# A change to a kernel

A Trainium2 kernel in Tile. Each change is traced through the code before it is run; then its result is given, and at the end why.

## The inputs

From the reference program:

~~~python
D_MODEL = 1024
BATCH = 1
SEQ = 128
DEPTH = 1
DEC_BATCH = 1
DEC_SEQ = 512
PAST_LEN = 256
GRID_W = 64
HEAD_DIM = 64
MIX_A = D_MODEL // 2
MIX_B = D_MODEL // 4
MIX_C = D_MODEL - MIX_A - MIX_B
N_HEADS_A = MIX_A // (2 * HEAD_DIM)
KEY_DIM_B = HEAD_DIM
VAL_DIM_B = HEAD_DIM
N_HEADS_B = MIX_B // VAL_DIM_B
N_HEADS_C = MIX_C // HEAD_DIM
N_KV_C = N_HEADS_C // 2
GQA_GROUP = N_HEADS_C // N_KV_C
D_FF = 4 * D_MODEL
Q_BLOCK = 128
CHUNK = 64
ROPE_THETA = 10000.0
ROPE_AXIS_PAIRS = HEAD_DIM // 4
ALPHA = (2 * DEPTH) ** 0.25
BETA = (8 * DEPTH) ** -0.25
LN_EPS = 1e-6
RMS_EPS = 1e-6
F_MIN = 1e-6
PROJ_SIZES = (MIX_A, MIX_A, MIX_A,
              N_HEADS_B * KEY_DIM_B, N_HEADS_B * KEY_DIM_B,
              N_HEADS_B * KEY_DIM_B,
              N_HEADS_B * VAL_DIM_B, N_HEADS_B * VAL_DIM_B,
              MIX_C, N_KV_C * HEAD_DIM, N_KV_C * HEAD_DIM)
N_IN = sum(PROJ_SIZES)
kernel_name = 'hybrid_diffusion_diffattn_hgrn2_gqa_step'
~~~

## The kernel

This version passes the check below. Parts that the changes do not touch are left out, as marked.

~~~python
import itertools
import math
from contextlib import ExitStack
import numpy as np
import concourse.bass as bass
import concourse.tile as tile
from concourse import mybir
from concourse._compat import with_exitstack
F32 = mybir.dt.float32
F32R = mybir.dt.float32r
U8 = mybir.dt.uint8
AF = mybir.ActivationFunctionType
ALU = mybir.AluOpType
AX = mybir.AxisListType
PSUM = bass.MemoryType.PSUM
P = 128
D = 1024
NK = D // P
NTOK = 640
NT = NTOK // P
# ... lines 21 to 24 left out
HD = 64
NHA = 4
NHB = 4
DFF = 4 * D
NF = DFF // P
HALF = NTOK // 2
ALPHA = 2.0 ** 0.25
# ... lines 32 to 38 left out
CH = 64
# ... lines 40 to 44 left out
NWS = 5
NWR = 2
WPOS = (0, 1, 3, 5)
COL_QA, COL_KA, COL_VA = 0, 512, 1024
COL_QB, COL_FF, COL_FB, COL_IB = 1536, 1792, 2048, 2304
COL_C = 2816
# ... lines 51 to 53 left out
def hybrid_layer_kernel(ctx: ExitStack, tc: tile.TileContext, T):
    nc = tc.nc
    V, A, G, PE = nc.vector, nc.scalar, nc.gpsimd, nc.tensor
    A.preload_act_table_set("natural_log_exp_and_others")
    const = ctx.enter_context(tc.tile_pool(name="const", bufs=1))
    right = ctx.enter_context(ExitStack())
    wp = right.enter_context(tc.tile_pool(name="wp", bufs=NWS, side="right"))
# ... lines 61 to 63 left out
    ident = ctile("ident", [P, P])
    sel = ctile("sel", [P, 2 * P], F32R)
    grows = ctile("grows", [P, D], F32R)
    eps = ctile("eps", [P, 1])
# ... lines 68 to 72 left out
    def split(hi, lo, src):
        A.copy(hi, src)
        V.tensor_tensor(lo, src, f32(hi), op=ALU.subtract)
    def wslots(name, src, cols, kper, row0=0, nslot=None, swap=False, pool=wp):
        n = sum(w for _, w in cols)
        nslot = nslot or NK // kper
        out = []
        for s in range(nslot):
            raw = pool.tile([P, kper * n], F32, tag="wr", name=f"{name}_r{s}", bufs=NWR)
            lo = pool.tile([P, kper * n], F32R, tag="wl", name=f"{name}_l{s}", bufs=NWS)
            hi = pool.tile([P, kper * n], F32R, tag="wh", name=f"{name}_h{s}", bufs=NWS)
            lv = lo.rearrange("p (k n) -> p k n", n=n)
            rv = raw.rearrange("p (k n) -> p k n", n=n)
            off = 0
            r0 = row0 + s * kper * P
            for c0, w in cols:
                nc.sync.dma_start(
                    rv[:, :, off : off + w],
                    src[r0 : r0 + kper * P, c0 : c0 + w].rearrange("(k p) n -> p k n", p=P),
                )
                off += w
            hv = hi.rearrange("p (k n) -> p k n", n=n)
            if swap:
                for k in range(kper):
                    h_, l_ = (v[:, k, 0:256].rearrange("p (h d c) -> p d h c", d=2, h=2) for v in (hv, lv))
                    split(h_, l_, rv[:, k, 0:256].rearrange("p (d h c) -> p d h c", d=2, h=2))
                if n > 256:
                    split(hv[:, :, 256:n], lv[:, :, 256:n], rv[:, :, 256:n])
            else:
                split(hi, lo, raw)
            for k in range(kper):
                out.append((hv[:, k, :], lv[:, k, :]))
        return out
    def mm3(ps, s, m, start, stop):
        PE.matmul(ps, s[0], m[0], start=start, stop=False)
        PE.matmul(ps, s[0], m[1], start=False, stop=False)
        PE.matmul(ps, s[1], m[0], start=False, stop=stop)
# ... lines 110 to 112 left out
    def ada_rows(r, ps, parts, bias=None):
# ... lines 114 to 137 left out
    NXT, NMISC, NADA = 1, 1, 1
    pp = startps.enter_context(tc.tile_pool(name="startps", bufs=1, space=PSUM, reuse_waits="tile"))
    with ExitStack() as sctx:
        sp = sctx.enter_context(tc.tile_pool(name="startsb", bufs=1, reuse_waits="tile"))
# ... lines 142 to 164 left out
        def ada_load(j):
            parts = []
            for s in range(2):
                raw = sp.tile([P, 4, 2, P], F32, tag="adar0", name=f"adaw{j}_{s}", bufs=12)
# ... lines 169 to 187 left out
        acc = [pp.tile([P, 512], F32, tag=f"acc{i}", name=f"acc{i}") for i in range(5)]
# ... lines 189 to 199 left out
        with tc.manual_schedule(engines={mybir.EngineType.PE}):
            for j in range(NK):
# ... lines 202 to 227 left out
                pm = pp.tile([P, 512], F32, tag="misc", name=f"psm{j}", bufs=NMISC)
# ... lines 229 to 243 left out
    p1 = big.enter_context(tc.tile_pool(name="p1", bufs=1, reuse_waits="tile"))
# ... lines 245 to 255 left out
    for i, kind in enumerate("bbq"):
        dst = b_tile(i) if kind == "b" else p1t("u4", [P, NTOK], name="b_q0")
        for sl, ps in ((slice(0, 384), acc[i][:, 0:384]), (slice(384, NTOK), acc[3 + i // 2][:, i % 2 * 256 : i % 2 * 256 + 256])):
# ... lines 259 to 267 left out
    pps = big.enter_context(tc.tile_pool(name="p1ps", bufs=2, space=PSUM, reuse_waits="tile"))
# ... lines 269 to 323 left out
        A.activation(t, t, AF.Exp, scale=-1.0)
        A.activation(t, t, AF.Ln, bias=one)
        A.activation(t, t, AF.Exp, scale=-1.0)
# ... lines 327 to 338 left out
        ps = ps_mm(f"ps{name}{a}")
# ... lines 340 to 354 left out
        V.tensor_tensor(q, q, t, op=ALU.mult)
    def tok_gemm(name, c0, dst, eng):
        wk = wslots(f"w{name}", T["w_in"], ((c0, 256),), 4)
# ... lines 358 to 372 left out
    for st in sts:
# ... lines 374 to 378 left out
    def b_scores(h):
# ... lines 380 to 382 left out
        src = bq[h // 2][(h % 2) * HD : (h % 2 + 1) * HD, :]
# ... lines 384 to 388 left out
        st = sts[h % 2]
# ... lines 390 to 399 left out
        V.tensor_tensor(qhat, qhat, q, op=ALU.mult)
        khts = []
        for p0, npair in GROUPS:
# ... lines 403 to 414 left out
            pt = ps_o(f"pskht{h}{p0}")
# ... lines 416 to 420 left out
            def blocks(dst, kt, qt, w, first, rows_=slice(0, P)):
                for i in range(n // w):
                    o = i * w % P
                    tc_ = slice(i * w, (i + 1) * w)
                    c0 = i * w // P * CH + i * w % CH
# ... lines 426 to 466 left out
    def b_state(h, parts):
        hc, att, qhat, dec, st, stn, khts = parts
# ... lines 469 to 488 left out
    def b_out(h, parts):
        hc, att, qhat, dec, st, stn, khts = parts
# ... lines 491 to 493 left out
        with tc.manual_schedule(engines={mybir.EngineType.PE}):
# ... lines 495 to 503 left out
    def b_final():
# ... lines 505 to 507 left out
        g1 = gb.rearrange("p t v -> p (t v)")
# ... lines 509 to 512 left out
        A.activation(ss, ss, AF.Ln, scale=1.0 / HD, bias=eps)
        A.activation(ss, ss, AF.Exp, scale=-0.5)
# ... lines 515 to 518 left out
        V.tensor_tensor(sq, sq, g1, op=ALU.mult)
        V.tensor_tensor(o1, o1, sq, op=ALU.mult)
        for i in range(2):
            pt = ps_s(f"psbt{i}")
# ... lines 523 to 534 left out
        V.tensor_tensor(dst, dst, tmp, op=ALU.add)
# ... lines 536 to 543 left out
        g.src = (ck, cv)
# ... lines 545 to 549 left out
        for dst, src in zip((g.ck, g.cv), g.src):
# ... lines 551 to 564 left out
        for lo, n, srcs in ((0, NLAT, [z[:, g.kcol : g.kcol + P] for z in g.z[1:]]),
                            (NLAT, NPAST, [g.ck[:, 0, :], g.ck[:, 1, :]])):
# ... lines 567 to 573 left out
    def queries(g, pairs):
        if not hasattr(g, "q"):
            g.q = {}
        for j, (col, ms) in enumerate(pairs):
# ... lines 578 to 580 left out
            for hf, (tag, m) in enumerate(ms):
                qd = p1t(g.qtags[tag], [P, NLAT], F32R, name=f"q{g.name}{tag}")
                ql = p1t(g.ltags[tag], [P, NLAT], F32R, name=f"ql{g.name}{tag}")
                src = pq[hf * HD : (hf + 1) * HD, :]
# ... lines 585 to 601 left out
        ps = ps_s(f"pss{name}")
        qs = slice((t - 1) * P, t * P)
        for lo, n in ((0, 512), (512, 256)):
# ... lines 605 to 611 left out
    def transpose_p(pr, name):
        tags = ("u4", "u5", "a_vh", "a_vl") if name[0] == "C" else ("u4", "u5")
        pT = p1t(tags[next(pt_count) % len(tags)], [P, NKC, P], name=f"pT{name}")
        for s in range(2):
            pt = ps_o(f"pst{name}{s}")
            for c in range(3):
                PE.transpose(pt[:, c * P : (c + 1) * P], pr[:, (3 * s + c) * P : (3 * s + c + 1) * P], ident)
            dst = pT[:, 3 * s : 3 * s + 3, :].rearrange("p c t -> p (c t)")
            if s:
                V.tensor_copy(dst, pt[:, 0:384])
            else:
                A.copy(dst, pt[:, 0:384])
        return pT
    def av(po, g, pT, c0, n):
        for c in range(NKC):
            PE.matmul(po, pT[:, c, :], vals(g, c, c0, n), start=(c == 0), stop=(c == NKC - 1))
    pt_count = itertools.count()
    p_count = itertools.count()
    def a_gemm(h):
# ... lines 631 to 633 left out
        wk = wslots(f"wa{h}", T["w_in"], [(c + h * P, P) for c in (COL_QA, COL_KA, COL_VA)], 2)
        def tile_(t):
            ps = ps_mm(f"psA{h}{t}")
            for k in range(NK):
                mm3(ps[:, 0:384], xcols(k, t * P, P), wk[k], k == 0, k == NK - 1)
            if t == 0:
                z = z_tile(g, t)
                A.copy(z[:, 0:384], ps[:, 0:384])
                nc.gpsimd.dma_start(T["new_a_k"][:, h * P : (h + 1) * P], z[:, P : 2 * P])
                nc.gpsimd.dma_start(T["new_a_v"][:, h * P : (h + 1) * P], z[:, 2 * P : 3 * P])
            else:
                z = z_tile(g, t)
                rope(z[:, 0:256], ps[:, 0:256], z[:, 256:512], t - 1, 4)
                A.copy(z[:, 256:384], ps[:, 256:384])
            g.z.append(z)
        g.tiles = [lambda t=t: tile_(t) for t in range(NT)]
# ... lines 650 to 653 left out
    def a_norm(g, h):
        A.activation(g.ss, g.ss, AF.Ln, scale=1.0 / P, bias=epsA)
        A.activation(g.ss, g.ss, AF.Exp, scale=-0.5)
        for lo, hi in ((0, 1), (1, NT)):
            po = ps_o(f"psao{h}{lo}")
            for t in range(lo, hi):
                V.tensor_scalar(g.o[:, t, :], g.o[:, t, :], g.ss[:, t : t + 1], None, op0=ALU.mult)
                PE.transpose(po[:, (t - lo) * P : (t - lo + 1) * P], g.o[:, t, :], ident)
            A.mul(mixed[:, blk[h], lo * P : hi * P], po[:, 0 : (hi - lo) * P], subc)
    def a_ctx(g, h):
        ps = ps_s(f"pscs{h}").rearrange("p (m k) -> p m k", m=2)
        for m in range(2):
            r = slice(m * HD, (m + 1) * HD)
# ... lines 667 to 671 left out
        for m in range(2):
            A.activation(pr[:, m * P : (m + 1) * P], ps[:, m, 0:P], AF.Exp, bias=nm[:, m : m + 1],
                         accum_out=sm[:, m : m + 1])
        V.reciprocal(sm, sm)
        V.tensor_tensor(sm, sm, cvec, op=ALU.mult)
        V.tensor_scalar(pr[:, P : 2 * P], pr[:, P : 2 * P], sm[:, 1:2], None, op0=ALU.mult)
        V.scalar_tensor_tensor(pr[:, 0:P], pr[:, 0:P], sm[:, 0:1], pr[:, P : 2 * P], op0=ALU.mult, op1=ALU.add)
        pt = ps_o(f"psct{h}")
        PE.transpose(pt[:, 0:P], pr[:, 0:P], ident)
        A.copy(pr[:, 2 * P : 3 * P], pt[:, 0:P])
# ... lines 682 to 685 left out
    def a_prep(g, h):
        queries(g, [(0, ((2 * (h % 2), 0), (2 * (h % 2) + 1, 1)))])
        keys(g)
        g.o = p1t(("ao", "ao2")[h % 2], [P, NT, P], name=f"ao{h}")
        g.ss = p1t("ass", [P, NT], bufs=2, name=f"ass{h}")
        g.rs = {}
    def a_unit(g, h, t):
        nm = f"A{h}{t}"
        def s1():
# ... lines 695 to 699 left out
            V.scalar_tensor_tensor(pr[0], pr[1], rs[:, 2:3], pr[0], op0=ALU.mult, op1=ALU.add)
            g.rs[t] = rs
            return pr[0]
        def s3(pT):
# ... lines 704 to 707 left out
            if t == NT - 1:
                a_norm(g, h)
        return s1, s3, nm
    def pipeline(units, pre, post):
        prs, pts = {}, {}
        for n in range(len(units) + 2):
            for f in pre.get(n, ()):
                f()
            if n < len(units):
                prs[n] = units[n][0]()
            m = n - 1
            if 0 <= m < len(units):
                pts[m] = transpose_p(prs.pop(m), units[m][2])
            m = n - 2
            if 0 <= m < len(units):
                units[m][1](pts.pop(m))
            for f in post.get(n, ()):
                f()
    def c_gemm():
# ... lines 727 to 729 left out
        wk = wslots("wc", T["w_in"], ((COL_C, 512),), 2)
        def tile_(t):
            ps = ps_mm(f"psC{t}")
            for k in range(NK):
                mm3(ps, xcols(k, t * P, P), wk[k], k == 0, k == NK - 1)
# ... lines 735 to 737 left out
            V.tensor_reduce(ss, sq.rearrange("p (g v) -> p g v", v=HD), axis=AX.X, op=ALU.add)
            A.activation(ss, ss, AF.Ln, scale=1.0 / HD, bias=eps)
            A.activation(ss, ss, AF.Exp, scale=-0.5)
# ... lines 741 to 749 left out
            for lo, n, gg in ((0, 4, qng), (256, 2, kng)):
                zz = zn[:, lo : lo + n * HD].rearrange("p (g v) -> p g v", v=HD)
                V.tensor_tensor(zz, zz, gg.rearrange("p (o v) -> p o v", o=1).to_broadcast([P, n, HD]), op=ALU.mult)
            if t == 0:
                A.copy(z[:, 384:512], ps[:, 384:512])
                nc.gpsimd.dma_start(T["new_c_k"], z[:, 256:384])
                nc.gpsimd.dma_start(T["new_c_v"], z[:, 384:512])
            else:
                rt = p1t("tmp", [P, GMAX], bufs=3, name=f"rt{t}")
                rope(z[:, 0:384], zn, rt, t - 1, 6)
                A.copy(z[:, 384:512], ps[:, 384:512])
            g.z.append(z)
        g.tiles = [lambda t=t: tile_(t) for t in range(NT)]
        return g
    def c_ctx(g):
        ps = ps_s("psccs").rearrange("p (n k) -> p n k", n=2)
        for j in range(4):
            n = j // 2
            r = slice(n * HD, (n + 1) * HD)
# ... lines 769 to 773 left out
        for j in range(4):
            A.activation(pr[:, j * P : (j + 1) * P], ps[:, j // 2, (j % 2) * P : (j % 2 + 1) * P], AF.Exp, bias=nm[:, j : j + 1],
# ... lines 776 to 779 left out
        pt = ps_o("pscct")
        for j in range(4):
            PE.transpose(pt[:, j * P : (j + 1) * P], pr[:, j * P : (j + 1) * P], ident)
        A.copy(pr, pt)
        po = ps_o("pscco")
        for j in range(4):
            v0 = g.vcol + (j // 2) * HD
            r = slice(j % 2 * HD, (j % 2 + 1) * HD)
            PE.matmul(po[r, j // 2 * P : (j // 2 + 1) * P], g.z[0][:, v0 : v0 + HD], pr[:, j * P : (j + 1) * P],
                      start=True, stop=True)
        A.copy(mixed[:, 6:8, 0:P], po[:, 0:256].rearrange("p (i n) -> p i n", i=2))
    def c_ctx_qk(g):
# ... lines 792 to 794 left out
        for i, c in enumerate((0, P, 256)):
            PE.transpose(pc[:, i * P : (i + 1) * P], g.z[0][:, c : c + P], ident)
        A.copy(g.cqk[:, 2, :], pc[:, 256:384])
        A.mul(g.cqk[0:HD, 0, :], pc[0:HD, 0:P], QSCALE)
        A.mul(g.cqk[0:HD, 1, :], pc[HD:P, 0:P], QSCALE)
        A.mul(cq[HD:P, 0, :], pc[0:HD, P : 2 * P], QSCALE)
        A.mul(cq[HD:P, 1, :], pc[HD:P, P : 2 * P], QSCALE)
# ... lines 802 to 805 left out
    def c_unit(g, t, j):
        nm = f"C{t}{j}"
        def s1():
# ... lines 809 to 813 left out
        def s3(pT):
# ... lines 815 to 820 left out
            for c in range(NKC):
                v = vals(g, c, n * HD, HD)
                for r, w in ((slice(0, HD), g.pT), (slice(HD, P), pT)):
                    PE.matmul(g.po[r, n * P : (n + 1) * P], v, w[:, c, :], start=(c == 0), stop=(c == NKC - 1))
            if j == 3:
                A.copy(mixed[:, 6:8, t * P : (t + 1) * P], g.po[:, 0:256].rearrange("p (i n) -> p i n", i=2))
        return s1, s3, nm
    brow = const.tile([P, 2 * P], F32, tag="brow", name="brow")
    G.memset(brow, 0.0)
    def ada_part(c0, ps, r, bias=None):
        parts = []
        for s, tag in enumerate(("wh", "wl")):
            raw = wp.tile([P, 4, 256], F32, tag=tag, name=f"wad{c0}_{s}", bufs=NWS)
            nc.sync.dma_start(raw, T["w_ada"][s * 512 : (s + 1) * 512, c0 : c0 + 256].rearrange("(k p) n -> p k n", p=P))
            parts += [raw[:, k, :] for k in range(4)]
        ada_rows(r, ps, parts, bias)
    def ada_cols(c0, dst, k0, bias, r):
        pm = ps_mm(f"psada{c0}")
        ada_part(c0, pm, r)
        pm = pm[:, 256:260]
        for i in range(2):
            PE.matmul(pm[:, 2 * i : 2 * i + 2], r[:, i * P : (i + 1) * P], selc, start=True, stop=True)
        for i in range(2):
            V.tensor_scalar(dst[:, k0 + i, :], pm[:, 2 * i : 2 * i + 2], colc[:, bias + k0 + i : bias + k0 + i + 1], None, op0=ALU.add)
    def gate_part(c0, getps, r, i, parts=None, ps=None):
        for p in (0, 16):
            nc.gpsimd.dma_start(brow[p : p + 2, :], T["b_ada"][:, c0 : c0 + 256].to_broadcast([2, 256]))
        if parts is None:
            ada_part(c0, getps(f"psadag{c0}"), r, brow)
        else:
            ada_rows(r, ps, parts, brow)
        g = grows[:, i * 256 : (i + 1) * 256]
        A.copy(g, r)
        V.scalar_tensor_tensor(g, f32(g), lows, r, op0=ALU.mult, op1=ALU.add)
    gr, parts, tok, wks = {}, {}, {}, {}
    def scores(h):
        parts[h] = b_scores(h)
    def load(name):
        if name == "q1":
            wks[name] = wslots("wq1", T["w_in"], ((COL_QB + P, P),), 8)
        elif name == "fb2":
            wks[name] = wslots("wfb2", T["w_in"], ((COL_FF + P, P), (COL_FB + P, P)), 4, swap=True)
        elif name == "ib":
            tok[name] = tok_gemm("ib", COL_IB, ib, A.copy)
        elif name == "gb":
            tok[name] = tok_gemm("gb", COL_IB + 256, gb, A.copy)
        else:
            gr[0] = a_gemm(0)
    def start(h):
        gr[h] = a_gemm(h) if h < NHA else c_gemm()
    def tiles(h, *ts):
        for t in ts:
# ... lines 873 to 886 left out
    def ada(i, tag):
        r = p1t(tag, [P, 2 * P], name=f"ada{i}")
        if i < 8:
            c, dst, bias = ((3, sh2, 21), (4, sc2, 29))[i // 4]
            ada_cols(c * D + i % 4 * 256, dst, i % 4 * 2, bias, r)
        else:
            gate_part(2 * D + i % 4 * 256, ps_mm, r, i % 4)
    gates(0)
    load("ib")
# ... lines 896 to 899 left out
    load("fb2")
# ... lines 901 to 907 left out
    load("q1")
    b_state(0, parts[0])
    gates(2)
    scores(1)
    load("gb")
# ... lines 913 to 916 left out
    b_out(0, parts[0])
    tok["gb"](4)
    b_state(1, parts[1])
# ... lines 920 to 923 left out
    b_out(1, parts[1])
# ... lines 925 to 928 left out
    load("a0")
# ... lines 930 to 934 left out
    b_state(2, parts[2])
# ... lines 936 to 939 left out
    b_state(3, parts[3])
    lam_()
    gr[0].tiles[4]()
    b_out(2, parts[2])
    prep(0)
    prep_ctx(0)
    nu = NT - 1
    units = [None] * (NHA * nu + 4 * nu)
    pre, post = {}, {}
    for h in range(NHA):
        for t in range(1, NT):
            n = h * nu + t - 1
            pre.setdefault(n, []).append(lambda n=n, h=h, t=t: units.__setitem__(n, a_unit(gr[h], h, t)))
    def put(n, *fs):
        post.setdefault(n, []).extend(fs)
    put(0, lambda: b_out(3, parts[3]))
# ... lines 956 to 973 left out
    put(8, lambda: start(3))
    put(8, lambda: tiles(3, 0))
    put(8, lambda: tiles(3, 1))
    put(9, lambda: tiles(3, 2))
    put(9, lambda: tiles(3, 3))
    put(10, lambda: tiles(3, 4))
    put(10, lambda: prep(3))
    put(10, lambda: prep_ctx(3))
    put(13, lambda: start(4))
    put(13, lambda: tiles(4, 0))
    put(13, lambda: tiles(4, 1))
    put(13, lambda: tiles(4, 2))
    put(13, lambda: tiles(4, 3))
    put(13, lambda: tiles(4, 4))
    put(14, lambda: prep(4))
    put(16, lambda: queries(gr[NHA], [(P, ((2, 1), (3, 1)))]))
    put(18, lambda: prep_ctx(4))
    put(19, lambda: ada(11, "b_k0"))
    put(20, lambda: ada(8, "b_k0"))
    for t in range(1, NT):
        for j in range(4):
            n = NHA * nu + (t - 1) * 4 + j
            pre.setdefault(n, []).append(lambda n=n, t=t, j=j: units.__setitem__(n, c_unit(gr[NHA], t, j)))
    pipeline(units, pre, post)
    a2 = ctile("a2", [P, NK, 2])
    b2 = ctile("b2", [P, NK, 2])
    for v in range(2):
        V.tensor_tensor(a2[:, :, v], sc2[:, :, v], colc[:, 0:8], op=ALU.mult)
        V.tensor_tensor(b2[:, :, v], sc2[:, :, v], colc[:, 8:16], op=ALU.mult)
# ... lines 1003 to 1012 stand in the diff
            split(mparts[lo][0][:, k], mparts[lo][1][:, k], mixed[:, blk[k], lo : lo + n])
    def mcols(k, t):
        h, l = mparts[0 if t < 3 else 384]
        c = t % 3 * P
        return (h[:, k, c : c + P], l[:, k, c : c + P])
    big.close()
    xnp = ctx.enter_context(tc.tile_pool(name="xnp", bufs=1, reuse_waits="tile"))
    xn = xnp.tile([P, NT, D], F32, tag="xn", name="xn")
# ... lines 1021 to 1027 stand in the diff
    psums = ctx.enter_context(ExitStack())
    fps = [psums.enter_context(tc.tile_pool(name="outps", bufs=8, space=PSUM, reuse_waits="tile"))]
# ... lines 1030 to 1049 stand in the diff
        return out
    def small(tag, shape, name, bufs=2):
        return rowp.tile(shape, F32, tag=tag, name=name, bufs=bufs)
    def residual(t, n, ps, grow, alpha):
        sl = slice(n * 512, (n + 1) * 512)
        g = grow[1 if t == 0 else 0]
        tmp = small("t2k", [P, 512], f"rt{alpha}{t}{n}", 3)
        V.tensor_tensor(tmp, ps, g, op=ALU.mult)
        if alpha is None:
            V.tensor_tensor(xn[:, t, sl], xn[:, t, sl], tmp, op=ALU.add)
        else:
            V.scalar_tensor_tensor(xn[:, t, sl], xn[:, t, sl], alpha, tmp, op0=ALU.mult, op1=ALU.add)
    stats = {}
    def half_stats(t, n, tagn):
        if n == 0:
            stats[t] = rowp.tile([P, 2, 6], F32, tag=f"bs{t}", name=f"bs{tagn}{t}")
        V.bn_stats(stats[t][:, n, :], xn[:, t, n * 512 : (n + 1) * 512])
    def mean_rstd(t, tagn):
        mv = small("mv", [P, 3], f"mv{tagn}{t}")
        V.bn_aggr(mv[:, 0:2], stats[t])
        A.activation(mv[:, 1:2], mv[:, 1:2], AF.Ln, bias=eps)
# ... lines 1071 to 1131 stand in the diff
            r = get(f"{nm}{q}")
# ... lines 1133 to 1296 stand in the diff
    l1 = [[hp.tile([P, NTOK], F32, tag=f"hid{NF - 8 + 2 * i + q}", name=f"{nm}{q}")[:, 0:512] for q in range(2)]
          for i, nm in enumerate(("ln1_g", "ln1_b"))]
    def alpha_rows():
        for i, nm in enumerate(("ln1_g", "ln1_b")):
            for q in range(2):
                nc.gpsimd.dma_start(l1[i][q], T[nm][:, q * 512 : (q + 1) * 512].to_broadcast([P, 512]))
                A.mul(l1[i][q], l1[i][q], ALPHA)
        for t in range(NT):
            for q in range(2):
                sl = slice(q * 512, (q + 1) * 512)
                V.tensor_tensor(xn[:, t, sl], xn[:, t, sl], l1[0][q], op=ALU.mult)
                V.tensor_tensor(xn[:, t, sl], xn[:, t, sl], l1[1][q], op=ALU.add)
        for i in range(NF - 8, NF - 4):
# ... lines 1310 to 1319 stand in the diff
                nc.sync.dma_start(raw, T["w_ff2"][i * P : (i + 2) * P, n * 512 : (n + 1) * 512].rearrange("(k p) n -> p k n", p=P))
                wk = [ep.tile([P, 2, 512], F32R, tag=f"w{p}{w % NWS}", name=f"wg{n}_{i}{p}") for p in "hl"]
                split(*wk, raw)
            if n == 0 and i in parked:
                nc.sync.dma_start(hid[i], parked[i])
            g = next(gs)
            hh, hl = (ep.tile([P, NTOK], F32R, tag=f"g{p}{g % 8}", name=f"g{p}{n}{i}") for p in "hl")
            split(hh, hl, hid[i])
            if n == 0 and m == 9:
                alpha_rows()
            wall.append([p[:, i % 2] for p in wk])
            hall.append((hh, hl))
            if m < last:
# ... lines 1333 to 1339 stand in the diff
        for t in range(NT):
            ts_ = slice(t * P, (t + 1) * P)
            for m in range(last, NF):
                mm3(acc[t], (hall[m][0][:, ts_], hall[m][1][:, ts_]), wall[m], False, m == NF - 1)
            residual(t, n, acc[t], g2r, None)
            half_stats(t, n, "b")
            if n == 1:
                nmu, rstd = mean_rstd(t, "b")
                for q in range(2):
                    sl = slice(q * 512, (q + 1) * 512)
                    V.scalar_tensor_tensor(xn[:, t, sl], xn[:, t, sl], nmu, l2[0][q], op0=ALU.add, op1=ALU.mult)
                for q in range(2):
                    sl = slice(q * 512, (q + 1) * 512)
                    V.scalar_tensor_tensor(xn[:, t, sl], xn[:, t, sl], rstd, l2[1][q], op0=ALU.mult, op1=ALU.add)
                    dst = T["y_prompt"] if t == 0 else T["y_sample"][(t - 1) * P : t * P, :]
                    nc.sync.dma_start(dst[:, sl], xn[:, t, sl])
_SHAPES = {
    "x_prompt": (128, 1024), "x_sample": (512, 1024),
    "cache_a_k": (256, 512), "cache_a_v": (256, 512), "cache_c_k": (256, 128), "cache_c_v": (256, 128),
    "state_b_fwd": (4, 64, 64), "state_b_bwd": (4, 64, 64), "c": (8, 128), "c_ctx": (8, 128),
    "w_ada": (1024, 6144), "b_ada": (1, 6144), "w_in": (1024, 3328), "w_out": (1024, 1024),
    "lam_q1": (1, 64), "lam_k1": (1, 64), "lam_q2": (1, 64), "lam_k2": (1, 64), "subln_g": (1, 128),
    "lb_logits_fwd": (4, 64), "lb_logits_bwd": (4, 64), "gnorm_g": (1, 64), "qnorm_g": (1, 64),
    "knorm_g": (1, 64), "ln1_g": (1, 1024), "ln1_b": (1, 1024), "ln2_g": (1, 1024), "ln2_b": (1, 1024),
    "w_ff1": (1024, 4096), "w_ff2": (4096, 1024),
}
_OUTS = [
    ("y_prompt", (128, 1024), (1, 128, 1024)), ("y_sample", (512, 1024), (1, 512, 1024)),
    ("new_a_k", (128, 512), (1, 1, 128, 4, 2, 64)), ("new_a_v", (128, 512), (1, 1, 128, 4, 128)),
    ("new_c_k", (128, 128), (1, 1, 128, 2, 64)), ("new_c_v", (128, 128), (1, 1, 128, 2, 64)),
    ("new_state_fwd", (4, 64, 64), (1, 1, 4, 64, 64)), ("new_state_bwd", (4, 64, 64), (1, 1, 4, 64, 64)),
]
def _constants():
# ... lines 1373 to 1387 left out
    scanm = np.ones((P, NTOK), f)
# ... lines 1389 to 1391 left out
def kernel(**inputs):
# ... lines 1393 to 1396 left out
    def add(name, a):
# ... lines 1398 to 1400 left out
    for name, shape in _SHAPES.items():
        add(name, np.asarray(inputs[name]).reshape(shape))
    add("b_ada8", np.asarray(inputs["b_ada"]).reshape(48, 128))
    add("ln1_g8", np.asarray(inputs["ln1_g"]).reshape(8, 128))
    add("ln1_b8", np.asarray(inputs["ln1_b"]).reshape(8, 128))
    for name, a in _constants().items():
        add(name, a)
    for name, shape, _ in _OUTS:
# ... lines 1409 to 1412 left out
    return tuple(r.results[0][f"out_{name}"].reshape(full) for name, _, full in _OUTS)
~~~

## The check

Each version is built for the chip and then run in the instruction-level simulator with its race detector on. The run must end, and the outputs must be finite and agree with the reference within bounds. A version can fail by a data race, a semaphore race, a deadlock, NaN or inf, wrong values, a read of memory that it has not written, or a refusal by the build. The simulator fills memory that was never written with NaN and refuses most reads of bytes that still belong to an earlier tile. Tile gives a tile its slot at its first write; tiles of one tag take their slots in the order in which the code first writes them, while other ready work may be reordered; a deadlock over slots is found when the kernel is built.

## Change 1, to the kernel above

~~~diff
--- before.py
+++ after.py
@@ -1003,10 +1003,14 @@
     V.tensor_tensor(b2, b2, sh2, op=ALU.add)
     right.close()
     out = ExitStack()
-    wop = out.enter_context(tc.tile_pool(name="wop", bufs=NWS, side="right", reuse_waits="tile"))
-    mparts = {}
+    wop = out.enter_context(tc.tile_pool(name="wop", bufs=1, side="right", reuse_waits="tile"))
+    wo_raw = wop.tile([P, 2, 1024], F32, tag="wr", name="wo_raw")
+    for i in (3, 0, 1, 2, 4):
+        wop.tile([P, 2, 1024], F32R, tag=f"w{i}", name=f"wo_{i}")
+    mparts, mpool = {}, {}
     for i, (lo, n) in enumerate(((384, 256), (0, 384))):
         mp = out.enter_context(tc.tile_pool(name=f"mxp{i}", bufs=1, side="right", reuse_waits="tile"))
+        mpool[lo] = mp
         mparts[lo] = [mp.tile([P, NK, n], F32R, tag=f"mx{p}", name=f"mx{p}{lo}") for p in "hl"]
     for lo, n in ((0, 384), (384, 256)):
         for k in range(NK):
@@ -1021,7 +1025,7 @@
     for t in range(NT):
         nc.gpsimd.dma_start(xn[:, t, :], T["x_prompt"] if t == 0 else T["x_sample"][(t - 1) * P : t * P, :])
     rowp = ctx.enter_context(tc.tile_pool(name="rowp", bufs=1, reuse_waits="tile"))
-    stp = ctx.enter_context(tc.tile_pool(name="stp", bufs=2, reuse_waits="tile"))
+    stp = ctx.enter_context(tc.tile_pool(name="stp", bufs=1, reuse_waits="tile"))
     dram = ctx.enter_context(tc.tile_pool(name="hdram", bufs=1, space=bass.MemoryType.DRAM))
     stens = ctx.enter_context(ExitStack())
     sps = stens.enter_context(tc.tile_pool(name="stens", bufs=1, reuse_waits="tile"))
@@ -1030,20 +1034,17 @@
     def ps_f(name):
         return fps[0].tile([P, 512], F32, tag="f", name=name)
     sums = {}
-    def parts(pool, *names):
+    def parts(*names):
         for n in names:
-            sums[n] = [pool.tile([P, 4, HALF], F32R, tag=f"{n}{p}", name=f"{n}{p}") for p in "hl"]
-    parts(sps, "a11", "a12", "s2", "s1", "a22")
-    rawp = ExitStack()
-    raws = rawp.enter_context(tc.tile_pool(name="quads", bufs=1, reuse_waits="tile"))
-    raws = {(i, j): raws.tile([P, 4, HALF], F32, tag=f"q{i}{j}", name=f"q{i}{j}") for i in range(2) for j in range(2)}
-    def st_tile(name):
-        return stp.tile([P, 2, NTOK], F32, tag="st", name=name)
-    def gate_rows(name, n):
+            t = sps.tile([P, 2, 4, HALF], F32R, tag=n, name=n)
+            sums[n] = [t[:, 0], t[:, 1]]
+    rawp = stens.enter_context(tc.tile_pool(name="quads", bufs=1, reuse_waits="tile"))
+    raws = {(i, j): rawp.tile([P, 4, HALF], F32, tag=f"q{i}{j}", name=f"q{i}{j}") for j in range(2) for i in range(2)}
+    def gate_rows(name, n, pss=None):
         out = []
         for v in range(2):
             row = rowp.tile([P, 512], F32, tag=f"row{v}", name=f"{name}{n}{v}")
-            pm = ps_f(f"psab{name}{n}{v}")
+            pm = pss[v] if pss else ps_f(f"psab{name}{n}{v}")
             PE.matmul(pm, sel[:, v * P : (v + 1) * P], grows[:, n * 512 : (n + 1) * 512], start=True, stop=True)
             A.copy(row, pm)
             out.append(row)
@@ -1071,61 +1072,140 @@
         A.activation(mv[:, 1:2], mv[:, 1:2], AF.Exp, scale=-0.5)
         V.tensor_scalar(mv[:, 2:3], mv[:, 0:1], -1.0, None, op0=ALU.mult)
         return mv[:, 2:3], mv[:, 1:2]
-    def normalize(t):
-        nmu, rstd = mean_rstd(t, "a")
-        V.tensor_tensor(nmu, nmu, rstd, op=ALU.mult)
-        A.activation(xn[:, t, :], xn[:, t, :], AF.Identity, scale=rstd, bias=nmu)
-    def to_h2(t):
-        v = 1 if t == 0 else 0
-        parts = ((0, 64, 0, 256), (64, 64, 1, 0)) if t == 2 else ((0, P, t // 3, t * P - t // 3 * HALF),)
+    def norm_stats(t):
+        mv = small("mv", [P, 3], f"mva{t}")
+        V.bn_aggr(mv[:, 0:2], stats[t])
+        V.tensor_scalar(mv[:, 2:3], mv[:, 0:1], -1.0, None, op0=ALU.mult)
+        return mv
+    def normalize(t, mv):
+        A.activation(mv[:, 1:2], mv[:, 1:2], AF.Ln, bias=eps)
+        A.activation(mv[:, 1:2], mv[:, 1:2], AF.Exp, scale=-0.5)
+        A.mul(mv[:, 2:3], mv[:, 2:3], mv[:, 1:2])
+        A.activation(xn[:, t, :], xn[:, t, :], AF.Identity, scale=mv[:, 1:2], bias=mv[:, 2:3])
+    pst = {}
+    def turn(t):
         for q in range(2):
-            pt = ps_f(f"psh{t}{q}")
+            pst[t, q] = ps_f(f"psh{t}{q}")
             for k in range(4):
                 kk = q * 4 + k
-                PE.transpose(pt[:, k * P : (k + 1) * P], xn[:, t, kk * P : (kk + 1) * P], ident)
+                PE.transpose(pst[t, q][:, k * P : (k + 1) * P], xn[:, t, kk * P : (kk + 1) * P], ident)
+    def h2(t, q):
+        v = 1 if t == 0 else 0
+        spans = ((0, 64, 0, 256), (64, 64, 1, 0)) if t == 2 else ((0, P, t // 3, t * P - t // 3 * HALF),)
+        for o, n, th, c0 in spans:
             for k in range(4):
                 kk = q * 4 + k
-                for o, n, th, c0 in parts:
-                    A.activation(raws[th, q][:, k, c0 : c0 + n], pt[:, k * P + o : k * P + o + n], AF.Identity,
-                                 scale=a2[:, kk, v : v + 1], bias=b2[:, kk, v : v + 1])
-    def split_sum(n, src, cols=slice(0, HALF)):
-        split(sums[n][0][:, :, cols], sums[n][1][:, :, cols], src[:, :, cols])
-    def first_sums(s1, s2, *span):
-        c = slice(*span)
-        V.tensor_tensor(s1[:, :, c], raws[1, 0][:, :, c], raws[1, 1][:, :, c], op=ALU.add)
-        V.tensor_tensor(s2[:, :, c], s1[:, :, c], raws[0, 0][:, :, c], op=ALU.subtract)
-        split_sum("s2", s2, c)
-        split_sum("s1", s1, c)
-        split_sum("a22", raws[1, 1], c)
-    def last_sums(s2):
-        s3 = st_tile("s3r").rearrange("p a b -> p (a b)").rearrange("p (k n) -> p k n", n=HALF)
-        V.tensor_tensor(s3, raws[0, 0], raws[1, 0], op=ALU.subtract)
-        V.tensor_tensor(s2, raws[0, 1], s2, op=ALU.subtract)
-        rawp.close()
-        parts(stens.enter_context(tc.tile_pool(name="stens2", bufs=1, reuse_waits="tile")), "s3", "s4")
-        split_sum("s3", s3)
-        split_sum("s4", s2)
-    for n in range(2):
-        g1r = gate_rows("g1", n)
-        wk = wslots(f"wo{n}", T["w_out"], ((n * 512, 512),), 2, pool=wop)
-        for t in range(NT):
-            ps = ps_f(f"pswo{n}{t}")
-            for k in range(NK):
-                mm3(ps, mcols(k, t), wk[k], k == 0, k == NK - 1)
-            residual(t, n, ps, g1r, ALPHA)
-            half_stats(t, n, "a")
-            if n == 1:
-                normalize(t)
-                if 0 < t < 4:
-                    to_h2(t - 1)
-                if t == 3:
-                    split_sum("a11", raws[0, 0])
-                    split_sum("a12", raws[0, 1])
+                dst, src = raws[th, q][:, k, c0 : c0 + n], pst[t, q][:, k * P + o : k * P + o + n]
+                if q:
+                    V.tensor_scalar(dst, src, a2[:, kk, v : v + 1], b2[:, kk, v : v + 1], op0=ALU.mult, op1=ALU.add)
+                else:
+                    A.activation(dst, src, AF.Identity, scale=a2[:, kk, v : v + 1], bias=b2[:, kk, v : v + 1])
+    def split_sum(n, src, lo=0, hi=HALF):
+        split(sums[n][0][:, :, lo:hi], sums[n][1][:, :, lo:hi], src[:, :, lo:hi])
+    NU = NF // 2
+    U = {}
+    class Unit:
+        pass
+    def load(u, pool, tag):
+        g = U[u] = Unit()
+        g.w = {}
+        g.r = pool.tile([P, 2, 4, 2, P], F32, tag=tag, name=f"wf_r{u}")
+        for i in range(2):
+            nc.sync.dma_start(
+                g.r[:, i].rearrange("p k c n -> p k (c n)"),
+                T["w_ff1"][i * 512 : (i + 1) * 512, u * 256 : (u + 1) * 256].rearrange("(k p) n -> p k n", p=P),
+            )
+    def b_sums(u, pool, tag):
+        g = U[u]
+        r = g.r
+        g.t = t = pool.tile([P, 4, 4, P], F32, tag=tag, name=f"wf_t{u}")
+        V.tensor_tensor(t[:, 0:2], r[:, :, :, 1, :], r[:, 0].rearrange("p k c n -> p c k n"), op=ALU.subtract)
+        V.tensor_tensor(t[:, 2], r[:, 1, :, 1, :], t[:, 0], op=ALU.subtract)
+        V.tensor_tensor(t[:, 3], r[:, 1, :, 0, :], t[:, 2], op=ALU.subtract)
+    f12, f3 = [None] * 2, [None] * 2
+    def take(u, what, lo=None, hi=None):
+        g, o = U[u], u % 2
+        names, off, src = {
+            1: (("b11",), 0, lambda: g.r[:, 0:1, :, 0, :]),
+            2: (("b21", "b22"), 2, lambda: g.r[:, 1].rearrange("p k c n -> p c k n")),
+            3: (("t1", "t3", "t2", "t4"), 0, lambda: g.t),
+        }[what]
+        lo, hi = lo or 0, hi or len(names)
+        if what == 3:
+            h, l = f3[o][0][:, lo:hi], f3[o][1][:, lo:hi]
+        else:
+            n = len(names)
+            h, l = f12[o][:, off + lo : off + hi], f12[o][:, off + n + lo : off + n + hi]
+        split(h, l, src()[:, lo:hi])
+        for i in range(lo, hi):
+            g.w[names[i]] = (h[:, i - lo], l[:, i - lo])
+    def wo_weights(n):
+        out = []
+        for s in range(4):
+            i = n * 4 + s
+            w = wop.tile([P, 2, 1024], F32R, tag=f"w{i % NWS}", name=f"wo{n}_{s}")
+            raw = wo_raw[:, i % 2]
+            nc.sync.dma_start(raw.rearrange("p (k n) -> p k n", n=512),
+                              T["w_out"][s * 256 : (s + 1) * 256, n * 512 : (n + 1) * 512].rearrange("(k p) n -> p k n", p=P))
+            split(w[:, 0], w[:, 1], raw)
+            out += [(w[:, 0, k * 512 : (k + 1) * 512], w[:, 1, k * 512 : (k + 1) * 512]) for k in range(2)]
+        return out
+    def wo_gemm(t, n, wk):
+        ps = ps_f(f"pswo{n}{t}")
+        for k in range(NK):
+            mm3(ps, mcols(k, t), wk[k], k == 0, k == NK - 1)
+        return ps
+    g1r = gate_rows("g1", 0)
+    wk = wo_weights(0)
+    for t in range(NT):
+        ps = wo_gemm(t, 0, wk)
+        residual(t, 0, ps, g1r, ALPHA)
+        half_stats(t, 0, "a")
+        if t == 0:
+            load(0, sps, "s1")
+            load(1, sps, "a22")
+        if t == 2:
+            b_sums(0, sps, "s2")
+        if t == 3:
+            b_sums(1, stp, "st")
+    region = ctx.enter_context(ExitStack())
+    region.enter_context(tc.manual_schedule(engines={mybir.EngineType.PE, mybir.EngineType.Activation, mybir.EngineType.DVE}))
+    wk = wo_weights(1)
+    parts("a11", "a12")
+    mvs = {}
+    for t in range(NT):
+        ps = wo_gemm(t, 1, wk)
+        if t == 0:
+            g1r = gate_rows("g1", 1)
+        if 0 < t < 4:
+            turn(t - 1)
+        residual(t, 1, ps, g1r, ALPHA)
+        half_stats(t, 1, "a")
+        mvs[t] = norm_stats(t)
+        if t == 4:
+            break
+        if t > 0:
+            h2(t - 1, 0)
+            h2(t - 1, 1)
+        normalize(t, mvs[t])
+        if t == 1:
+            f3[0] = [wop.tile([P, 4, 4, P], F32R, tag=tag, name=f"wf3{p}0") for p, tag in (("h", "wr"), ("l", "w3"))]
+            take(0, 3)
+        if t == 2:
+            f12 = [mpool[0].tile([P, 6, 4, P], F32R, tag=f"mx{p}", name=f"wf12{p}") for p in "hl"]
+            split_sum("a11", raws[0, 0], 0, 256)
+            split_sum("a12", raws[0, 1], 0, 256)
+        if t == 3:
+            split_sum("a12", raws[0, 1], 256)
+            split_sum("a11", raws[0, 0], 256)
+            take(0, 1)
+            take(0, 2, 0, 1)
     psums.close()
-    out.close()
     fps[0] = psums.enter_context(tc.tile_pool(name="ffps", bufs=2, space=PSUM, reuse_waits="tile"))
-    mid = ExitStack()
-    fw = mid.enter_context(tc.tile_pool(name="fw", bufs=1, side="right", reuse_waits="tile"))
+    for b in "xyzf":
+        fps[0].tile([P, 512], F32, tag=b, name=f"ps_{b}")
+    f3[1] = [mpool[384].tile([P, 4, 4, P], F32R, tag=f"mx{p}", name=f"wf3{p}1") for p in "hl"]
+    kept = wop.tile([P, 6, HALF], F32, tag="w4", name="kept")
     def l_rows(nm, get):
         out = []
         for q in range(2):
@@ -1133,164 +1213,209 @@
             nc.gpsimd.dma_start(r, T[nm][:, q * 512 : (q + 1) * 512].to_broadcast([P, 512]))
             out.append(r)
         return out
-    for tag, n in (("fr0", 16), ("f1h0", 4), ("f1l0", 4), ("f1h1", 4), ("f1l1", 4), ("f2h0", 8), ("f2l0", 8),
-                   ("f3h0", 16), ("f3l0", 16), ("fr1", 16), ("ft", 16), ("f2h1", 8), ("f2l1", 8), ("f3h1", 16), ("f3l1", 16), ("pad", 6)):
-        fw.tile([P, n * P], F32, tag=tag, name=f"{tag}_")
-    NU = NF // 2
     hid = {}
-    def weights(u):
-        o = u % 2
-        r = fw.tile([P, 2, 4, 2, P], F32, tag=f"fr{o}", name=f"wf_r{u}")
-        for i in range(2):
-            nc.sync.dma_start(
-                r[:, i].rearrange("p k c n -> p k (c n)"),
-                T["w_ff1"][i * 512 : (i + 1) * 512, u * 256 : (u + 1) * 256].rearrange("(k p) n -> p k n", p=P),
-            )
-        w = {}
-        def take(tag, names, src):
-            hi, lo = (fw.tile([P, len(names), 4, P], F32R, tag=f"{tag}{p}{o}", name=f"w{tag}{p}{u}") for p in "hl")
-            split(hi, lo, src)
-            w.update((n, (hi[:, i], lo[:, i])) for i, n in enumerate(names))
-        def rows_():
-            take("f1", ("b11",), r[:, 0:1, :, 0, :])
-            take("f2", ("b21", "b22"), r[:, 1].rearrange("p k c n -> p c k n"))
-        def sums_():
-            t = fw.tile([P, 4, 4, P], F32, tag="ft", name=f"wf_t{u}")
-            V.tensor_tensor(t[:, 0:2], r[:, :, :, 1, :], r[:, 0].rearrange("p k c n -> p c k n"), op=ALU.subtract)
-            V.tensor_tensor(t[:, 2], r[:, 1, :, 1, :], t[:, 0], op=ALU.subtract)
-            V.tensor_tensor(t[:, 3], r[:, 1, :, 0, :], t[:, 2], op=ALU.subtract)
-            take("f3", ("t1", "t3", "t2", "t4"), t)
-        return w, rows_, sums_
-    class Unit:
-        pass
-    units = {}
-    def unit(u, w):
-        g = Unit()
-        g.w = w
-        g.ps = {b: fps[0].tile([P, 512], F32, tag=b, name=f"ps{b}{u}") for b in "xyz"}
-        return g
+    def banks(u):
+        U[u].ps = {b: fps[0].tile([P, 512], F32, tag=b, name=f"ps{b}{u}") for b in "xyz"}
     def prod(u, b, sn, wn, start):
-        g = units[u]
-        ps = g.ps[b][:, 0:HALF]
+        ps = U[u].ps[b][:, 0:HALF]
         sh, sl = sums[sn]
-        wh, wl = g.w[wn]
+        wh, wl = U[u].w[wn]
         for k in range(4):
             for i, (a_, b_) in enumerate(((wh, sh), (wh, sl), (wl, sh))):
                 PE.matmul(ps, a_[:, k, :], b_[:, k, :], start=start and k == 0 and i == 0, stop=k == 3 and i == 2,
                           skip_group_check=True)
     def keep(u, i):
-        t = fw.tile([P, HALF], F32, tag="fs", name=f"hs{u}{i}", bufs=4)
-        A.copy(t, units[u].ps["x"][:, 0:HALF])
-        return t
+        t = kept[:, (3 * u + i - 1) % 6, :]
+        A.copy(t, U[u].ps["x"][:, 0:HALF])
+        setattr(U[u], f"s{i}", t)
     def relu2(v, src, on_act):
         if on_act:
             A.activation(v, src, AF.Relu)
             A.activation(v, v, AF.Square)
         else:
             V.scalar_tensor_tensor(v, src, 0.0, src, op0=ALU.max, op1=ALU.mult)
-    def out_sum(u, b, kept, j, th, on_act):
-        g = units[u]
-        v = g.h[:, j, th * HALF : (th + 1) * HALF]
-        V.tensor_tensor(v, g.ps[b][:, 0:HALF], kept, op=ALU.add)
+    def out_sum(u, b, s, j, th, on_act):
+        g = U[u]
+        v = st[:, u % 2, j, th * HALF : (th + 1) * HALF]
+        V.tensor_tensor(v, g.ps[b][:, 0:HALF], s, op=ALU.add)
         relu2(v, v, on_act)
     def m1(u):
         prod(u, "x", "a11", "b11", True)
-        units[u].s1 = keep(u, 1)
+        keep(u, 1)
     def m2(u):
         prod(u, "y", "a12", "b21", True)
-    def first_out(u):
-        units[u].h = st_tile(f"hid{u}")
-        out_sum(u, "y", units[u].s1, 0, 0, False)
     def m6(u):
         prod(u, "x", "s2", "t2", False)
-        units[u].s2 = keep(u, 2)
     def m5(u):
         prod(u, "z", "s1", "t1", True)
     def m7(u):
         prod(u, "x", "s3", "t3", False)
-        out_sum(u, "z", keep(u, 3), 1, 1, False)
+        keep(u, 3)
     def m4(u):
         prod(u, "x", "a22", "t4", False)
-        relu2(units[u].h[:, 0, HALF:NTOK], units[u].ps["x"][:, 0:HALF], True)
-        store(u, 0)
     def m3(u):
         prod(u, "z", "s4", "b22", False)
-        out_sum(u, "z", units[u].s2, 1, 0, True)
+    def c11(u):
+        out_sum(u, "y", U[u].s1, 0, 0, False)
+    def c22(u):
+        out_sum(u, "z", U[u].s3, 1, 1, False)
+    def c21(u):
+        relu2(st[:, u % 2, 0, HALF:NTOK], U[u].ps["x"][:, 0:HALF], True)
+        store(u, 0)
+    def c12(u):
+        out_sum(u, "z", U[u].s2, 1, 0, True)
         store(u, 1)
     parked = {}
     def store(u, j):
         i = 2 * u + j
-        t = units[u].h[:, j, :]
+        t = st[:, u % 2, j, :]
         if i < NF - 4:
             parked[i] = dram.tile([P, NTOK], F32, tag=f"hd{i}", name=f"hd{i}")
             nc.gpsimd.dma_start(parked[i], t)
         else:
             hid[i] = t
-    def gate2(i):
-        r = fw.tile([P, 2, 4, 2, P], F32, tag=f"fr{i % 2}", name=f"wad2{i}").rearrange("p i k c n -> p i k (c n)")
+    def gate2(i, tag):
+        r = wop.tile([P, 2, 4, 256], F32, tag=tag, name=f"wad2{i}")
         c0 = 5 * D + i * 256
         for h in range(2):
             nc.sync.dma_start(r[:, h], T["w_ada"][h * 512 : (h + 1) * 512, c0 : c0 + 256].rearrange("(k p) n -> p k n", p=P))
-        gate_part(c0, None, small("t2k", [P, 512], f"adar2{i}", 3)[:, 0:256], i, [r[:, h, k] for h in range(2) for k in range(4)],
-                  fps[0].tile([P, 512], F32, tag="f", name=f"psadag2{i}"))
-    s1r, s2r = (st_tile(n).rearrange("p a b -> p (a b)").rearrange("p (k n) -> p k n", n=HALF) for n in ("s1r", "s2r"))
-    with tc.manual_schedule(engines={mybir.EngineType.PE}):
-        w0, rows0, sums0 = weights(0)
-        w1, rows1, sums1 = weights(1)
-        rows0()
-        to_h2(3)
-        units[0], units[1] = unit(0, w0), unit(1, w1)
-        m1(0)
-        rows1()
-        first_sums(s1r, s2r, 0, 192)
-        m1(1)
-        m2(0)
-        to_h2(4)
-        first_sums(s1r, s2r, 192, HALF)
-        sums0()
-        m2(1)
-        last_sums(s2r)
-        first_out(0)
-        m6(0)
-        m5(0)
-        sums1()
-        m7(0)
-        first_out(1)
-        m6(1)
-        m4(0)
-        m3(0)
-        m5(1)
-        m7(1)
-        for u in range(2, NU):
-            w, rows_, sums_ = weights(u)
-            units[u] = unit(u, w)
-            rows_()
-            sums_()
-            m1(u)
+        return lambda: gate_part(c0, None, small("t2k", [P, 512], f"adar2{i}", 3)[:, 0:256], i,
+                                 [r[:, h, k] for h in range(2) for k in range(4)],
+                                 fps[0].tile([P, 512], F32, tag="f", name=f"psadag2{i}"))
+    s1r, s2r, s3r = (wop.tile([P, 4, HALF], F32, tag=f"w{i}", name=f"s{i + 1}r") for i in range(3))
+    def sums12(lo, hi):
+        c = slice(lo, hi)
+        V.tensor_tensor(s1r[:, :, c], raws[1, 0][:, :, c], raws[1, 1][:, :, c], op=ALU.add)
+        V.tensor_tensor(s2r[:, :, c], s1r[:, :, c], raws[0, 0][:, :, c], op=ALU.subtract)
+    banks(0)
+    banks(1)
+    m1(0)
+    turn(3)
+    m2(0)
+    h2(3, 0)
+    take(1, 1)
+    h2(3, 1)
+    normalize(4, mvs[4])
+    m1(1)
+    turn(4)
+    take(1, 2, 0, 1)
+    sums12(0, 192)
+    m2(1)
+    take(1, 3, 2, 3)
+    h2(4, 0)
+    h2(4, 1)
+    parts("s2")
+    split_sum("s2", s2r, 0, 192)
+    sums12(192, HALF)
+    split_sum("s2", s2r, 192)
+    m6(0)
+    keep(0, 2)
+    parts("s1")
+    split_sum("s1", s1r)
+    m6(1)
+    keep(1, 2)
+    load(2, wop, "w0")
+    m5(0)
+    V.tensor_tensor(s3r, raws[0, 0], raws[1, 0], op=ALU.subtract)
+    sums["s3"] = [rawp.tile([P, 4, HALF], F32R, tag=f"q{i}0", name=f"s3{i}") for i in range(2)]
+    take(1, 3, 0, 2)
+    split_sum("s3", s3r)
+    m5(1)
+    take(1, 2, 1, 2)
+    take(1, 3, 3, 4)
+    m7(0)
+    take(0, 2, 1, 2)
+    parts("a22")
+    split_sum("a22", raws[1, 1])
+    m7(1)
+    V.tensor_tensor(s2r, raws[0, 1], s2r, op=ALU.subtract)
+    sums["s4"] = [rawp.tile([P, 4, HALF], F32R, tag=f"q{i}1", name=f"s4{i}") for i in range(2)]
+    st = stp.tile([P, 2, 2, NTOK], F32, tag="st", name="st")
+    c11(0)
+    m4(0)
+    split_sum("s4", s2r)
+    load(3, wop, "w1")
+    c21(0)
+    c22(0)
+    m3(0)
+    take(2, 1)
+    c11(1)
+    c22(1)
+    m4(1)
+    c21(1)
+    c12(0)
+    m3(1)
+    take(2, 2)
+    b_sums(2, wop, "w2")
+    c12(1)
+    take(2, 3)
+    pair0 = {}
+    def first_pair():
+        f = f12[0].rearrange("p a k n -> p a (k n)")
+        gh, gl = (f3[0][i].rearrange("p a k n -> p (a k n)")[:, 0 : 2 * NTOK].rearrange("p (i n) -> p i n", n=NTOK) for i in range(2))
+        pair0.update(w=[f[:, 0:2], f[:, 2:4]], g=[gh, gl])
+    for u in range(2, NU):
+        more = u + 1 < NU
+        gate = None
+        banks(u)
+        if u + 2 < NU:
+            load(u + 2, wop, f"w{u % 2}")
+        elif more:
+            raw0 = wop.tile([P, 2, 512], F32, tag=f"w{u % 2}", name="wg0_0r")
+            nc.sync.dma_start(raw0, T["w_ff2"][(NF - 4) * P : (NF - 2) * P, 0:512].rearrange("(k p) n -> p k n", p=P))
+        m1(u)
+        if u > 2:
+            c22(u - 1)
+        if more:
+            b_sums(u + 1, wop, "w2")
+            take(u + 1, 1)
+        if u > 2:
             m4(u - 1)
+            c21(u - 1)
             m3(u - 1)
-            m2(u)
-            first_out(u)
-            m6(u)
-            m5(u)
-            m7(u)
+            c12(u - 1)
+        if more:
+            take(u + 1, 2)
+        else:
+            first_pair()
+            split(*pair0["w"], raw0)
+        m2(u)
+        c11(u)
+        if more:
+            take(u + 1, 3)
             if 8 <= u < 12:
-                gate2(u - 8)
-        m4(NU - 1)
-        m3(NU - 1)
-    psums.close()
-    mid.close()
+                gate = gate2(u - 8, f"w{(u + 1) % 2}")
+        else:
+            split(*pair0["g"], st[:, 0])
+        m6(u)
+        keep(u, 2)
+        m5(u)
+        m7(u)
+        if gate:
+            gate()
+    acc = [fps[0].tile([P, 512], F32, tag=b, name=f"psy0{t}") for t, b in enumerate("ffxyz")]
+    wall = [[p[:, i] for p in pair0["w"]] for i in range(2)]
+    hall = [[p[:, i] for p in pair0["g"]] for i in range(2)]
+    def first_rows(*ts):
+        for t in ts:
+            for m in range(2):
+                mm3(acc[t], [p[:, t * P : (t + 1) * P] for p in hall[m]], wall[m], m == 0, False)
+    c22(NU - 1)
+    first_rows(0)
+    m4(NU - 1)
+    c21(NU - 1)
+    first_rows(1)
+    m3(NU - 1)
+    c12(NU - 1)
+    first_rows(2, 3, 4)
+    region.close()
+    out.close()
     stens.close()
-    fps[0] = ctx.enter_context(tc.tile_pool(name="endps", bufs=8, space=PSUM, reuse_waits="tile"))
     hp = ctx.enter_context(tc.tile_pool(name="hidp", bufs=1, reuse_waits="tile"))
     ep = ctx.enter_context(tc.tile_pool(name="ep", bufs=1, side="right", reuse_waits="tile"))
-    for o in range(NWR):
-        ep.tile([P, 2, 512], F32, tag=f"wr{o}", name=f"wr_{o}")
-    for o in range(8):
-        for tag, n in ((f"wh{o}", 1024), (f"wl{o}", 1024), (f"gh{2 * o}", NTOK), (f"gl{2 * o}", NTOK),
-                       (f"gh{2 * o + 1}", NTOK), (f"gl{2 * o + 1}", NTOK)):
-            if o < (NWS if tag[0] == "w" else 4):
-                ep.tile([P, n], F32R, tag=tag, name=f"{tag}_")
+    for tag in ("wh2", "wl2", "gh5", "gl5", "wr1", "wh1", "wl1", "gh2", "gl2", "gh3", "gl3", "gh4", "gl4", "wh3", "wl3", "wh4", "wl4",
+                "wr0", "wh0", "wl0", "gh0", "gl0", "gh1", "gl1", "gh6", "gl6", "gh7", "gl7"):
+        ep.tile([P, NTOK] if tag[0] == "g" else [P, 2, 512], F32 if tag[1] == "r" else F32R, tag=tag, name=f"{tag}_")
     order = [NF - 4, NF - 3] + list(range(NF - 4)) + [NF - 2, NF - 1]
     for i in range(NF - 8):
         hid[i] = hp.tile([P, NTOK], F32, tag=f"hid{i}", name=f"hidb{i}")
@@ -1310,10 +1435,15 @@
             hid[i] = hp.tile([P, NTOK], F32, tag=f"hid{i}", name=f"hidb{i}")
     ws, gs = itertools.count(), itertools.count()
     for n in range(2):
-        acc = [ps_f(f"psy{n}{t}") for t in range(NT)]
         last = NF - 8
-        wall, hall = [], []
+        if n:
+            psums.close()
+            fps[0] = ctx.enter_context(tc.tile_pool(name="endps", bufs=8, space=PSUM, reuse_waits="tile"))
+            acc = [ps_f(f"psy{n}{t}") for t in range(NT)]
+            wall, hall = [], []
         for m, i in enumerate(order):
+            if n == 0 and m < 2:
+                continue
             if i % 2 == 0:
                 w = next(ws)
                 raw = ep.tile([P, 2, 512], F32, tag=f"wr{w % NWR}", name=f"wg{n}_{i}r")
@@ -1333,7 +1463,7 @@
                 for t in range(NT):
                     ts_ = slice(t * P, (t + 1) * P)
                     mm3(acc[t], (hh[:, ts_], hl[:, ts_]), wall[m], m == 0, False)
-        g2r = gate_rows("g2", n)
+        g2r = gate_rows("g2", n, [fps[0].tile([P, 512], F32, tag=b, name=f"psabg2{b}") for b in "xy"] if n == 0 else None)
         if n == 1:
             l2 = [l_rows(nm, lambda name, i=i: hp.tile([P, NTOK], F32, tag=f"hid{2 * i + int(name[-1])}", name=name)[:, 0:512])
                   for i, nm in enumerate(("ln2_g", "ln2_b"))]
~~~

### Trace

1. The hunks in order.
   - Pools: `wop` becomes `bufs=1` with tags `wr`, `w0`..`w4`. `mpool` keeps the two `mxp` pools.
   - `stp` goes to `bufs=1`.
   - `parts` always allocates in `sps`, one `[P, 2, 4, HALF]` tile per name. `quads` stays open until `stens` closes.
   - `normalize`/`to_h2` become `norm_stats`, `normalize`, `turn`, `h2`.
   - `weights` becomes `load`, `b_sums` and `take`. The raw weights of units 0 and 1 go to `sps` tags `s1` and `a22`. The sums go to `s2` of `sps` and `st` of `stp`.
   - `wo_weights`/`wo_gemm` replace `wslots` for `w_out`.
   - A `manual_schedule` region now covers PE, Activation and DVE, up to `region.close()`.
   - The unit schedule is rewritten, with `kept`, `st`, `f12` and `f3` as persistent buffers. `s3`/`s4` reuse the `quads` tags.
   - The first two rows of the final GEMM move into the region, on PSUM tags `ffxyz`. `endps` opens only for `n == 1`.

2. Slots of `wop`. `i = n * 4 + s` gives w0, w1, w2, w3 for n=0 and w4, w0, w1, w2 for n=1. `wo_raw[:, i % 2]` alternates two halves of one tile. `f3[0]` takes `wr` and `w3`, at 4·4·128·4 = 8192 bytes, equal to 2·1024·4. Is `w3` free at t=1 of the second loop? Its last readers are the n=0 matmuls, all earlier on PE. Is `wr` free? Its last readers are the splits of `wo_weights(1)`, written before the loop. Both are released by earlier instructions.

3. Slots of `mpool`. `f12` is 6·4·128·4 = 12288 bytes, and `mx` for 384 columns is 8·384·4 = 12288. It is first written by `take(0, 1)` at t=3, after `wo_gemm(2, 1)`, the last user of columns 0..383. `f3[1]` is 8192 bytes against 8·256·4 = 8192, first written by `take(1, 3, 2, 3)`, after `wo_gemm(4, 1)`. Nothing there waits on a later instruction.

4. Contents of `take`. For `b11`, hi is index 0 and lo is index 1. For `b21`, `b22`, hi is 2, 3 and lo is 4, 5. Six planes match the shape. The names `t1, t3, t2, t4` follow planes 0..3 of `g.t`, as in the removed code. `take(1, 3, 2, 3)` gives t2 before `m6(1)`, `take(1, 3, 0, 2)` gives t1 and t3 before `m5(1)`, and `take(1, 3, 3, 4)` gives t4 before `m4(1)`. Every key is set before its `prod`.

5. Quadrants. Tokens 0..319 go to half 0, and t=2 is cut at 64. At t=2 the splits take columns 0:256 (tiles 0 and 1), and at t=3 columns 256:320, after `h2(2, ...)`. `sums12(0, 192)` follows `h2(3, ...)` and `sums12(192, HALF)` follows `h2(4, ...)`. The DVE half of `h2` is a `tensor_scalar` with one PSUM input and per-partition scalars. The Trainium skill's PSUM page limits a VectorE instruction to one PSUM tensor input and does not count pointer scalars, so it is legal.

6. `s3` and `s4` in the `quads` tags. `s3` takes q00 and q10. The last readers of those raws are the a11 split, `sums12`, and the `s3r` subtraction, all written before `split_sum("s3", s3r)`. `s4` takes q01 and q11. Their readers are the a12 split, `sums12`, `split_sum("a22", raws[1, 1])` and the `s2r` subtraction, all earlier. Those tags pass on cleanly.

7. The `sps` and `stp` tags get the same question: does every old tile have its last reader before the new tile's first write? The old tiles are r0 in `s1` (`load(0, sps, "s1")`), r1 in `a22`, the sums of unit 0 in `s2`, and the sums of unit 1 in `st`.
   - `s2`: t0 is read by `take(0, 3)` at t=1, long before `parts("s2")`. It closes.
   - `st`: t1 is last read by `take(1, 3, 3, 4)`, before `st = stp.tile(...)` and its first write in `c11(0)`. It closes.
   - `a22`: r1 is read by `b_sums(1, ...)`, `take(1, 1)`, `take(1, 2, 0, 1)` and `take(1, 2, 1, 2)`. The last of these stands before `parts("a22")`. It closes.
   - `s1`: r0 is read by `b_sums(0, ...)`, `take(0, 1)` and `take(0, 2, 0, 1)` at t=3, and by `take(0, 2, 1, 2)`. The last stands after `m7(0)`. The new tile is made by `parts("s1")` and first written by `split_sum("s1", s1r)`, just after `keep(0, 2)`. The old tile's last reader comes later than the new tile's first write.

8. Following that one. `take(0, 2, 1, 2)` evaluates `g.r[:, 1].rearrange("p k c n -> p c k n")[:, 1:2]` with `g = U[0]`, and `g.r` is still the r0 tile, because no second `load(0, ...)` exists. Could `s1` have a second slot? `sps` is `bufs=1` and both `tile()` calls use tag `s1` in that same pool without a `bufs` override, so there is one slot. The release of r0 depends on all its accessors, and `take(0, 2, 1, 2)` is one of them through the ACT copy and the DVE subtract of `split`.

9. Can the later read move ahead? `region.enter_context(tc.manual_schedule(engines={... PE, ... Activation, ... DVE}))` is entered before `wo_weights(1)` and closed after `first_rows(2, 3, 4)`. Both the write and the read fall inside it. The first write of the new `s1` tile is `A.copy(hi, src)`, and the read is another `A.copy` further along the same ACT order. The order on ACT is:
   - `A.copy` into the new `s1` tile, which waits for r0's slot;
   - the hi copies of `take(1, 3, 0, 2)`, `split_sum("s3")`, `take(1, 2, 1, 2)`, `take(1, 3, 3, 4)`, and `keep(0, 3)`;
   - `A.copy` of b22 from r0, which must complete before that slot can be freed.

   The first cannot start before the last, and the last may not pass the first. The Trainium skill's TensorE page states that ACT and DVE queues are strict FIFO, and the manual schedule fixes the build order in the same way. This is a cycle over a slot.

10. Might the builder hand over the slot at the `tile()` call and let the old read see new bytes? The slot is given at first write and released after all accessors, so the result is a missing slot, not a stale read. It does not depend on timing.

11. Remaining places, briefly.
    - PSUM `ffps`: four tags with two slots is eight banks. `turn(3)` takes both `f` slots, and `turn(4)` waits for `h2(3, 0)` and `h2(3, 1)`, which precede it on ACT and DVE. No cycle.
    - `wop`: `load(2, wop, "w0")` follows the last read of `s1r`, `load(3, wop, "w1")` follows the last read of `s2r`, and `b_sums(2, wop, "w2")` follows that of `s3r`. No cycle.
    - `kept`: `(3u + i - 1) % 6` gives 0, 1, 2 and 3, 4, 5, so unit 2 overwrites places read by `c12(0)` and earlier.
    - Space: the changed pools share the partition with parts whose sizes are partly left out, so no total is formed.

12. Forecast. The `mpool`, `quads`, `s2`, `a22`, `st`, `wop` and PSUM hand-overs close. The one that does not is tag `s1`: `split_sum("s1", s1r)` needs the slot of unit 0's raw weights while `take(0, 2, 1, 2)`, later on the same in-order engine, still reads them. It holds on every schedule and should surface as a slot deadlock when the kernel is built.

Verdict before the run: it deadlocks (chance of passing: 4 in 100).

### Result

The version deadlocked.

~~~text
DeadlockException: Deadlock detected!
Tile wf_r2_5749 (needed by I-5750, InstDMACopy from kernel.py::1114) is waiting for a slot of tag 'w0' of pool 'wop' (bufs=1); all of that tag's slots are held by s1r_5606.
Tile wf_r3_5838 (needed by I-5839, InstDMACopy from kernel.py::1114) is waiting for a slot of tag 'w1' of pool 'wop' (bufs=1); all of that tag's slots are held by s2r_5607.
Tile s1_5733 (needed by I-5734, InstTensorCopy from kernel.py::74) is waiting for a slot of tag 's1' (without tag= or offset=, a tile's tag is its name) of pool 'stens' (bufs=1); all of that tag's slots are held by wf_r0_5177.
If the tiles on a line above must be live at the same time, raise bufs= for their tag or give some of them another tag.
  line 1540, in kernel: with tile.TileContext(nc) as tc:
~~~

## Trying a fix

Steps 7 to 9 found it: s1_5733 waits for the one slot of 's1', held by wf_r0_5177, because `take(0, 2, 1, 2)` comes after `split_sum("s1", s1r)`. The waits of wf_r2_5749 and wf_r3_5838 follow from it. That last read must come first.

~~~diff
--- before.py
+++ after.py
@@ -1311,4 +1311,5 @@
     m6(0)
     keep(0, 2)
+    take(0, 2, 1, 2)
     parts("s1")
     split_sum("s1", s1r)
@@ -1325,5 +1326,4 @@
     take(1, 3, 3, 4)
     m7(0)
-    take(0, 2, 1, 2)
     parts("a22")
     split_sum("a22", raws[1, 1])
~~~

All accessors of `wf_r0` now precede the first write of `s1`, so its slot comes free and `s1r` and `s2r` can release `w0` and `w1`. Planes 3 and 5 of `f12[0]` have no other user before `m3(0)`, and no tile is added. The other printed hand-overs close on recounting. What remains is a second fault the deadlock hid, such as a race or wrong values in the later schedule, which the run had not reached. Chance of passing: 82 in 100.

The patched version passed the check.

The run confirms that with r0's last read first, the build finds an order and the check's other tests hold; it was not run on a chip. The patch cures the fault for the check. It gives up only the late place of unit 0's `b22` split, now ahead of the `s1` split; the tag reuse stays. The whole `take(0, 2)` could likewise stand at `t == 3`, but no run tried that.

## Why change 1 failed

The deciding rule: a tag's slot is held until its tile's last access. On an engine that a manually ordered region names, a later access cannot be moved ahead of the earlier work on that engine to free it.

Before the change the raw weights had tags `fr0` and `fr1` of pool `fw`, apart from the tag of `s1`.

On a chip. The build stops while the instructions are being ordered, so no program exists and nothing reaches a chip.

On a chip. The build stops while the instructions are being ordered, so no program exists and nothing reaches a chip.

The trace in hindsight. The forecast was right. Step 7 decided it, listing r0's readers in order against the first write of the new `s1` tile; step 8 settled that there is a single slot, and step 9 that the order on Activation is fixed. Recounted: 4·4·128·4 = 8192, 6·4·128·4 = 12288, 8·384·4 = 12288 and 8·256·4 = 8192 all hold. The list in step 9 leaves out `keep(1, 2)`, which changes nothing. Step 3 names the first write of `f12[0]` only: `f12` is two tiles, and `f12[1]` is first written by `take(1, 1)`, which also comes after `wo_gemm(2, 1)`, so its hand-over closes too. Step 11 formed no space total, for want of sizes in left-out lines; the patched version adds no tile and passes, so space is no second fault. Step 10's view that the slot is simply missing is confirmed by the message. No run of the patched version speaks against the other hand-overs that steps 7 and 11 closed.

To carry over. When a change lends a one-slot tag to a temporary tile, list every later access of that tile and check that none has to wait for the first write of the next tile of that tag, be it through its data or, in a manually ordered region, through the order on an engine that the region names.
